# A change to a kernel

A Trainium2 kernel in raw Bass. Each change is traced through the code before it is run; then its result is given, and at the end why.

## The inputs

From the reference program:

~~~python
D_MODEL = 1024
BATCH = 1
SEQ = 256
DEPTH = 1
N_HEADS = 8
QK_NOPE_DIM = 64
QK_ROPE_DIM = 32
V_HEAD_DIM = 64
Q_LORA_RANK = 256
KV_LORA_RANK = 128
ATTN_WIDTH = N_HEADS * V_HEAD_DIM
CONV_WIDTH = 512
CONV_K = 3
N_BRANCH = 2
BRANCH_WIDTH = 512
D_FF = 2816
N_SUB = 3
ROPE_THETA = 10000.0
Q_BLOCK = 128
EPS = 1e-6
IN_COLS = Q_LORA_RANK + KV_LORA_RANK + QK_ROPE_DIM + 3 * CONV_WIDTH + N_BRANCH * D_MODEL
GRID_W = 64
HEAD_DIM_A = 128
N_Q_HEADS_A = 8
N_KV_HEADS_A = 2
HEAD_DIM_B = 64
N_HEADS_PER_DIL = 4
DIL_PAIRS = ((128, 1), (512, 4), (2048, 16))
N_HEADS_B = N_HEADS_PER_DIL * len(DIL_PAIRS)
BAND_BLOCK = 64
N_REL_BUCKETS = 32
REL_MAX_DIST = 1024
D_FF_2 = 4 * D_MODEL
D_PLE = 256
NORM_EPS = 1e-6
NEG_INF = -1e30
SPLIT_SIZES = (
    N_Q_HEADS_A * HEAD_DIM_A,
    N_KV_HEADS_A * HEAD_DIM_A,
    N_KV_HEADS_A * HEAD_DIM_A,
    N_HEADS_B * HEAD_DIM_B,
    N_HEADS_B * HEAD_DIM_B,
    N_HEADS_B * HEAD_DIM_B,
    D_MODEL,
    D_MODEL,
)
def setup_inputs(seed=0):
    out = dict(first_inputs(seed))
    for name, value in second_inputs(seed + 1).items():
        if name != "x":
            out[name + "_2"] = value
    return out
def setup_inputs(seed=0):
    import zlib
    import numpy as np
    out = dict(_drawn_inputs(seed))
    spreads = {}
    factors = {'b_ada': 2.871,
     'q_a_norm': 8.0,
     'kv_a_norm': 8.0,
     'q_norm_nope': 8.0,
     'k_norm_nope': 8.0,
     'q_norm_rope': 8.0,
     'k_norm_rope': 8.0,
     'norm_mix_g_2': 7.644,
     'b_gate_2': 21.684,
     'q_norm_g_2': 8.0,
     'k_norm_g_2': 8.0,
     'norm_ple_g_2': 200.0,
     'norm_mlp_g_2': 5.835,
     'p_2': 3.428,
     'w_ple_gate_2': 4.888,
     'w_ple_2': 3.437}
    for name, (base, spread) in spreads.items():
        noise = np.random.default_rng([zlib.crc32(name.encode()), seed]).standard_normal(out[name].shape)
        drawn = base * np.exp(spread * noise) if base else spread * noise
        out[name] = __import__('jax').numpy.asarray(drawn.astype(out[name].dtype))
    for name, factor in factors.items():
        out[name] = (out[name] * factor).astype(out[name].dtype)
    return out
~~~

## The kernel

This version passes the check below. Parts that the changes do not touch are left out, as marked.

~~~python
from contextlib import ExitStack
import numpy as np
import concourse.bass as bass
from concourse import mybir
from concourse.alu_op_type import AluOpType as ALU
F32, F32R, I32, BF16 = mybir.dt.float32, mybir.dt.float32r, mybir.dt.int32, mybir.dt.bfloat16
FN = mybir.ActivationFunctionType
AXIS = mybir.AxisListType
NR, NS = 4, 4
U = 2048
D, T, NF, NH1 = 1024, 256, 8, 22
EPS = 1e-6
# ... lines 13 to 16 left out
Z_SCALE = -8192.0
# ... lines 18 to 23 left out
def unit_list():
    def tile(m, k, f):
        return (m, k, 128 * f, 128 * (f + 1))
    def chunks(tiles, n=16):
        return [("w", tiles[i:i + n]) for i in range(0, len(tiles), n)]
    def down(m, n, k0=0):
        return [tile(m, k0 + k, f) for f, ks in down_order(n) for k in ks]
# ... lines 31 to 43 left out
    def nat(m, ranges):
        w = sum(b - a for a, b in ranges)
        ks = U // w
        return [("w", [(m, k, a, b) for k in range(k0, k0 + ks) for a, b in ranges]) for k0 in range(0, 8, ks)]
# ... lines 48 to 51 left out
    ws = ffn_up("w13a", range(8, 22)) + chunks(down("w2a", 22))
    out += mix(ws, ada_pairs(16, 8) + ada_pairs(32, 8) + ada_pairs(24, 8) + ada_pairs(40, 8), ADA_1)
    ws = [("w", [tile("win", k, f) for k in range(8) for f in range(2)]),
# ... lines 55 to 66 left out
    ws = ffn_up("w13b", range(22)) + chunks(down("w2b", 22))
    out += mix(ws, ada_pairs(64, 8), ADA_3)
    ws = nat("win2", [(1024, 1536)]) + nat("win2", [(0, 512)]) + nat("win2", [(512, 1024)])
    ws += nat("win2", [(2304, 2816)]) + nat("win2", [(2816, 3072), (2048, 2304)]) + nat("win2", [(1536, 2048)])
    ws += nat("win2", [(3072, 3584)]) + nat("win2", [(3584, 3840)])
    for f in range(8):
        ws += [("w", [tile("win2", k, 30 + f) for k in range(8)] + [tile("woa", k, f) for k in range(8)])]
    ws += chunks([t for f in range(8) for t in [tile("win2", k, 38 + f) for k in range(8)]
                  + [tile("wob", k, f) for k in range(2)]])
    ws += chunks(down("wout2", 8))
    for half in range(2):
# ... lines 78 to 85 stand in the diff
            ("gates", 6), ("gates", 7)]
ADA_1 = [1, 3, 4, 5, 8, 10, 11, 13, 13, 15, 17, 17, 19, 19, 21, 23]
ADA_2 = [0, 4, 4, 4, 13, 14, 15, 19]
ADA_3 = [5, 6, 9, 17]
# ... lines 90 to 101 stand in the diff
    out, at = {}, 0
# ... lines 103 to 107 left out
OR, NROW = offsets(ROWS)
# ... lines 109 to 117 left out
class Issued:
    def __init__(self, ins):
        self.ins = ins
    def then_inc(self, signal, n):
        if self.ins is not None:
            self.ins.then_inc(signal.sem, n)
# ... lines 124 to 126 left out
    def wait_ge(self, signal, value):
        if self.passed.get(signal.name, 0) < value:
            self.passed[signal.name] = value
            if self.e is not None:
                self.e.wait_ge(signal.sem, value)
    def activation(self, o, i, func=FN.Copy, **kw):
        return Issued(self.e and self.e.activation(o, i, func, **kw))
    def tensor_tensor(self, *a):
        return Issued(self.e and self.e.tensor_tensor(*a))
    def tensor_scalar(self, *a, **kw):
        return Issued(self.e and self.e.tensor_scalar(*a, **kw))
    def scalar_tensor_tensor(self, *a):
        return Issued(self.e and self.e.scalar_tensor_tensor(*a))
# ... lines 140 to 149 left out
    def transpose(self, o, i, ident):
        return Issued(self.e and self.e.transpose(o, i, ident))
    def dma_start(self, o, i):
        return Issued(self.e and self.e.dma_start(o, i))
class Turn:
    def __init__(self, ap, before):
        self.ap, self.before = ap, before
# ... lines 157 to 159 left out
    def take(self):
        assert self.free is not None
        turn, self.free = Turn(self.ap, self.free), None
        turn.buf = self
        return turn
def done(turn, *events):
    turn.buf.free = events
class Ring:
    def __init__(self, bufs):
        self.bufs, self.i = bufs, 0
    def take(self):
        for _ in self.bufs:
            self.i += 1
            b = self.bufs[(self.i - 1) % len(self.bufs)]
            if b.free is not None:
                return b.take()
        raise AssertionError("every piece is held")
class Memory:
    def __init__(self, nc, ctx, wts, xt, c_in, pos, cols_in, rows_in, cons_in, cons2_in, relb, pT, scratch, out):
        self.nc, self.ctx = nc, ctx
        self.wts, self.xt, self.c_in, self.pos = wts, xt, c_in, pos
        self.cols_in, self.rows_in, self.cons_in, self.cons2_in = cols_in, rows_in, cons_in, cons2_in
        self.relb, self.pT, self.scratch, self.out = relb, pT, scratch, out
        def sb(name, shape, dt=F32):
            return ctx.enter_context(nc.sbuf_tensor("sb_" + name, shape, dt))
        self.raw = sb("raw", [128, NR, U])
        self.ring = sb("ring", [128, NS, 2, U], F32R)
# ... lines 187 to 193 left out
        self.junk = sb("junk", [128, 1024], BF16)[:, :]
        self.con = sb("con", [128, NCON])
        self.cols = sb("cols", [128, NC_])
        self.rows = sb("rows", [128, 64])
        self.mod = sb("mod", [128, 72])
        self.acol = sb("acol", [128, 24])
        self.gcol = sb("gcol", [128, 24])
        self.bhalf = sb("bhalf", [128, 16])
        self.acc = sb("acc", [128, T])[:, :]
# ... lines 203 to 209 stand in the diff
        self.nqf = sb("nqf", [128, 2, 8])
        self.kf = sb("kf", [128, 2, 2])
        self.smx = sb("smx", [128, 4, 8])
        self.rt = sb("rt", [128, 4, 2, 32])
        self.posi = sb("posi", [128, 2], I32)
        self.posf = sb("posf", [128, 2])
        self.zb = Ring([Buf(sb(f"zb{i}", [128, 2])[:, :]) for i in range(6)])
        self.tmp = Ring([Buf(sb(f"tmp{i}", [128, 512])[:, :]) for i in range(6)])
        self.tq = Ring([Buf(sb(f"tq{i}", [128, T])[:, :]) for i in range(4)])
        self.banks = [Buf(ctx.enter_context(nc.psum_tensor(f"bank{i}", [128, 512], F32))[:, :]) for i in range(8)]
        self.ident, self.ones = self.kc("ident"), self.kc("ones")
# ... lines 221 to 233 left out
    def cc(self, name, i=0, n=1):
        a = OC[name][0] + i
        return self.cols[:, a:a + n]
    def reg(self, kb, n, dt=None):
        assert kb * 256 + n <= RK * 256
        key = (kb, n, dt)
        if key not in self.regs:
            name = f"R{kb}_{n}" + ("" if dt is None else "r")
            self.regs[key] = self.nc.alloc_sbuf_tensor_at(name, [128, n], dt or F32, offset=self.R0 + kb * 1024)
        return self.regs[key][:, :]
# ... lines 244 to 246 left out
    def hk(self, k):
        return self.h[:, 0, k, 0:T], self.h[:, 1, k, 0:T]
# ... lines 249 to 280 left out
        return self.reg(16, 3072).rearrange("p (h k) -> p h k", h=12)
# ... lines 282 to 287 stand in the diff
    return ap.rearrange("p (h d) -> p h d", h=8)
# ... lines 289 to 292 left out
    def up(self, name, *events, by=1):
        s = self.m.sema(name)
        s.n += by
        for ev in events:
            self.m.events[ev] = (name, s.n)
        self.own = s, s.n
        return s, by
    def at(self, *event):
        if event not in self.m.events:
            assert self.e.e is None, event
            return self.m.sema("early"), 0
        name, n = self.m.events[event]
        return self.m.sema(name), n
    def last(self):
        return self.own
    def turn(self, *turns):
        for t in turns:
            for event in t.before:
                self.e.wait_ge(*self.at(*event))
class Plan:
# ... lines 313 to 324 left out
    def add(self, name, *args):
        self.steps.append((name, args))
# ... lines 327 to 340 left out
    def fill(self, n=1):
        for _ in range(0 if self.hold else n):
            self.piece()
# ... lines 344 to 351 left out
    def flush(self):
        while self.pend:
            self.piece()
# ... lines 355 to 365 left out
        for part in range(self.used * 2 // width, -(-(self.used + n) * 2 // width)):
# ... lines 367 to 372 left out
        before = self.tiles
# ... lines 374 to 381 left out
    def mm(self, n, name, *args):
        self.need(n)
        self.add(name, *args)
        self.went(n)
# ... lines 386 to 395 left out
    def square(self, st, f, permuted=False):
# ... lines 397 to 406 left out
    def token_factor(self, st, on_pool=False):
        bank = self.m.banks[7].take()
        self.add("token_sums", st, bank, self.last_square)
        done(self.last_square, ("sums", st))
        self.add("token_factor", st, bank, on_pool)
        return bank
    def x_norm(self, st, on_pool=False):
        bank = self.token_factor(st, on_pool)
        diag = []
        for i in range(2):
            g = self.m.tq.take()
            self.add("diagonal", st, i, g, on_pool)
            diag.append(g)
        return st, bank, diag
    def norm_rows(self, norm, func=FN.Copy):
        st, bank, diag = norm
        for i, g in enumerate(diag):
            self.add("spread", st, i, bank, g)
            done(g, ("spread", st, i))
        self.add("rbc", st, bank, func)
        done(bank, ("rbc", st))
# ... lines 428 to 442 left out
    def glu2(self, st, bk, j, between=None):
        banks = [bk.take(), bk.take()]
# ... lines 445 to 466 left out
    def down(self, st, bk, n, name):
        banks = {}
        for f, ks in down_order(n):
            if f not in banks:
                banks[f] = bk.take()
            for k in ks:
                self.mm(128, name, st, f, k, n, banks[f])
            if ks[-1] == n - 1:
                yield f, banks[f]
    def residual(self, st, f, bank, nst, permuted=False, shift=None):
# ... lines 477 to 487 left out
        B, tq = m.banks, m.tq
# ... lines 489 to 494 left out
        for _ in range(NR):
# ... lines 496 to 509 left out
        norm = self.x_norm("f1")
# ... lines 511 to 513 left out
        bk = [b.take() for b in B]
# ... lines 515 to 536 left out
        ring = Ring(B[0:7])
# ... lines 538 to 551 left out
        for f, bank in self.down("f1", ring, NH1, "down"):
# ... lines 553 to 555 left out
        B, tq, tmp = m.banks, m.tq, m.tmp
        bk = Ring(B[1:4] + B[5:7] + B[0:1])
        self.add("load_mask")
        def project(name, widths, between=None):
# ... lines 560 to 566 left out
        norm = []
# ... lines 568 to 652 left out
        def run(part, sums_at=None):
# ... lines 654 to 660 left out
        bk, A = Ring([B[2]] + B[4:7]), [B[0], B[3], B[1]]
# ... lines 662 to 712 left out
            def turn(h):
                b, p, pt = A[2].take(), p_b.pop(h), tmp.take()
                self.add("turn_1", h, b, p)
                done(p, ("turn_1", h))
                self.add("turned_1", h, b, pt)
                done(b, ("turned_1", h))
                pt_b[h] = pt
# ... lines 720 to 754 left out
        for f, bank in self.down("m1", bk, 8, "down_1"):
# ... lines 756 to 758 left out
        bk = Ring(m.banks[0:7])
        norm = []
# ... lines 761 to 766 left out
        first = self.glu2("f2", bk, 0, begin)
# ... lines 768 to 781 left out
        for f, bank in self.down("f2", bk, NH1, "down"):
# ... lines 783 to 785 left out
        B, tmp, tq = m.banks, m.tmp, m.tq
        bk = Ring(B[0:4])
        norm, made = [], []
# ... lines 789 to 840 left out
            def turn(n):
                b, p, pt = B[6].take(), p_b.pop(n), tmp.take()
                self.add("turn_p" + name, n, b, p)
                done(p, ("turn_p" + name, n))
                self.add("turned_p" + name, n, b, pt)
                done(b, ("turned_p" + name, n))
                pt_b[n] = pt
# ... lines 848 to 912 left out
        def gate(bank, f):
            q = tq.take()
            self.add("gate2_in", f, bank, q)
            self.add("gate2_tanh", f, q)
            self.fill()
            return q
# ... lines 919 to 945 left out
        for f, bank in self.down("m2", bk, 8, "down_2"):
# ... lines 947 to 952 left out
    def mlp(self):
        m = self.m
        bk, tmp, tq = Ring(m.banks[0:7]), m.tmp, m.tq
        self.add("load_p")
        for half in range(2):
            for f in range(0, 16, 2):
# ... lines 959 to 972 left out
                if half == 0 and f == 0:
                    norm = self.x_norm("ml")
                if half == 1 and f == 0:
                    self.add("p_hi")
                    self.fill()
# ... lines 978 to 984 stand in the diff
                self.add("residual_3", half, f, q)
                done(q, ("x", ("ml", half), f))
# ... lines 987 to 1047 stand in the diff
        yield
        for i in (1, 0, 2, 3):
            if 0 <= n - i < 8:
                stages[i](n - i)
class Sync(Program):
# ... lines 1053 to 1060 left out
    def load_c(self):
        m, e = self.m, self.e
        e.dma_start(m.reg(52, 1024)[0:1, :], m.c_in[0:1, :]).then_inc(*self.up("c_in", ("c",), by=16))
    def load_con(self):
        m, e = self.m, self.e
        e.dma_start(m.con[:, :], m.cons_in[:, :]).then_inc(*self.up("con_in", ("con",), by=16))
    def load_x(self):
        m, e = self.m, self.e
        e.dma_start(m.x[:, 0:4, :], m.xt[:, 0:4, :]).then_inc(*self.up("x0_in", ("x_in", 0), by=16))
# ... lines 1070 to 1091 left out
    def load_tables(self):
# ... lines 1093 to 1102 left out
        e.dma_start(m.reg(50, 128), m.relb[:, :]).then_inc(*self.up("rel_in", ("rel",), by=16))
    def bias_store(self):
# ... lines 1105 to 1107 left out
        e.dma_start(dst, m.reg(51, 512)[0:12, :].unsqueeze(1).to_broadcast([12, 64, 512])).then_inc(
            *self.up("scratch_out", ("scratch",), by=16))
    def load_bias(self, t):
# ... lines 1111 to 1116 left out
        rows = m.scratch[:, 0:64 * 764].rearrange("h (m w) -> m h w", w=764)
        for i in range(2):
            s = 255 - 2 * t - i
            e.dma_start(m.bias()[64 * i:64 * i + 64, :, :], rows[:, :, s:s + 256]).then_inc(
                *self.up(f"bias{i}_in", ("bias", t, i), by=16))
    def load_p(self):
# ... lines 1123 to 1133 stand in the diff
        e.wait_ge(*self.at("out", 1))
        e.wait_ge(*self.at("scratch"))
class Tensor(Program):
    def run(self):
        steps = {"spread_c": self.spread_c, "token_sums": self.token_sums, "spread": self.spread, "up": self.up_tile,
                 "up2": self.up2, "down": self.down, "down_1": self.down_1, "down_2": self.down_2,
                 "down_3": self.down_3, "project": self.project, "c_sums": self.c_sums, "queries": self.queries,
                 "keys": self.keys, "turn_heads": self.turn_heads, "scores_1": self.scores_1, "turn_1": self.turn_1,
                 "pv_1": self.pv_1, "branch": self.branch, "bias_table": self.bias_table, "natural": self.natural,
# ... lines 1143 to 1149 stand in the diff
                steps[name](*args)
    def weights(self, n):
        m, e = self.m, self.e
        if self.cur is None:
            self.cur, self.used = self.w, 0
        s, a = self.cur % NS, self.used
        width = m.widths[m.wunits[self.cur]]
        for part in range(a * 2 // width, -(-(a + n) * 2 // width)):
            e.wait_ge(*self.at("lo", self.cur, part))
        return m.ring[:, s, 0, a:a + n], m.ring[:, s, 1, a:a + n]
    def went(self, ins, n, *events):
        self.used += n
        if self.used == self.m.widths[self.m.wunits[self.cur]]:
            events += (("used", self.cur),)
            self.cur, self.w = None, self.w + 1
        if events:
            ins.then_inc(*self.up("products", *events))
    def product(self, o, w, x, start, stop):
        e = self.e
        e.matmul(o, w[0], x[0], start, False)
        e.matmul(o, w[0], x[1], False, False)
        return e.matmul(o, w[1], x[0], False, stop)
    def tile(self, o, x, start, stop, *events):
        w = self.weights(128)
        self.went(self.product(o, w, x, start, stop), 128, *events)
# ... lines 1175 to 1211 left out
    def down(self, st, f, k, n, bank):
        e = self.e
        if k == 0:
            self.turn(bank)
        e.wait_ge(*self.at("hid", st, k))
        self.tile(bank.ap[:, 0:T], self.m.pair(2 * k), k == 0, k == n - 1, *([("down", st, f)] if k == n - 1 else []))
# ... lines 1218 to 1229 left out
        self.tile(bank.ap[:, 0:T], self.m.pair(2 * k), k == 0, k == n - 1, *([("down", st, f)] if k == n - 1 else []))
# ... lines 1231 to 1235 left out
        self.tile(bank.ap[:, 0:T], self.m.hid2(k), k == 0, k == n - 1, *([("down", half, f)] if k == n - 1 else []))
# ... lines 1237 to 1243 left out
        ins = self.product(banks[i].ap[0:n, 0:T + 2], w, self.m.hk2(k), k == 0, k == 7)
# ... lines 1245 to 1318 left out
        for part in range(2):
# ... lines 1320 to 1391 left out
    def scores_b(self, n, *banks):
# ... lines 1393 to 1398 left out
        for g in range(3):
            i = 2 * g + a
            for side, b in enumerate(banks):
# ... lines 1402 to 1404 left out
                ins = e.matmul(o, m.QB()[rows, i, 128 * t:128 * t + 128], k, g == 0, True)
        ins.then_inc(*self.up("scoresB_ready", ("scores_B", n)))
    def turn_pb(self, n, b, p):
# ... lines 1408 to 1410 left out
        for i in range(4):
            ins = e.transpose(b.ap[:, 128 * i:128 * i + 128], p.ap[:, 128 * i:128 * i + 128], m.ident)
        ins.then_inc(*self.up("pB_turned", ("turn_pB", n)))
    def pv_b(self, n, o_bank, pts):
# ... lines 1415 to 1422 left out
        for i in range(4):
            v = m.vB(i if i < 2 else t)
            for side, pt in enumerate(pts):
                s = 2 * a + side + (0 if i < 2 else 4 * (i - 1))
                ins = e.matmul(o_bank.ap[64 * side:64 * side + 64, c:c + 128], v[:, 64 * s:64 * s + 64],
# ... lines 1428 to 1447 left out
    def up_3(self, half, f, k, i, bank):
        e = self.e
        if k == 0 and i == 0:
            self.turn(bank)
# ... lines 1452 to 1478 stand in the diff
        i = 8 * SUB[st] + f
        return m.acol[:, i:i + 1]
    return m.cc({"m2": "mix_g", "ml": "mlp_g", "pl": "ple_g"}[st], f)
def hx_tiles(m, st, f, permuted):
    src, (hi, lo) = m.x[:, f, :], m.hk(f)
    return (perm(src), classes(hi), classes(lo)) if permuted else (src, hi, lo)
B_PARTS = {"kB0": [("k", 0, 4)], "kqB": [("k", 4, 2), ("q", 4, 2)], "qB0": [("q", 0, 4)]}
class Scalar(Program):
    def run(self):
        steps = {"hi": self.hi, "silu_c": self.silu_c, "square_0": self.square_0, "rbc": self.rbc, "h_hi": self.h_hi,
# ... lines 1489 to 1497 left out
                 "vA_out": self.va_out, "qA_square": self.qa_square, "turned_2": self.turned_2, "exp_A": self.exp_a,
# ... lines 1499 to 1505 stand in the diff
                steps[name](*args)
    def hi(self, i, w):
        m, e = self.m, self.e
        e.wait_ge(*self.at("unit", i))
        if w >= NS:
            e.wait_ge(*self.at("used", w - NS))
        for p in range(2):
            a, b = m.half(w, p)
            e.activation(m.ring[:, w % NS, 0, a:b], m.raw[:, i % NR, a:b]).then_inc(
                *self.up("weights_hi", ("hi", w, p)))
    def silu_c(self, i, bank):
        m, e = self.m, self.e
        e.wait_ge(*self.at("spread_c", i))
        e.activation(m.csil[:, 512 * i:512 * i + 512], bank.ap, FN.Silu).then_inc(*self.up("c_silu", ("csil", i)))
    def square_0(self, f):
        m, e = self.m, self.e
        e.wait_ge(*self.at("x_in", f // 4))
        e.activation(m.reg(36 + f, 256), m.x[:, f, :], FN.Square).then_inc(*self.up("squares", ("square", "f1", f)))
    def square(self, st, f, b, permuted):
        m, e = self.m, self.e
        e.wait_ge(*self.at("x", X_OF[st], f))
# ... lines 1527 to 1535 left out
    def rbc(self, st, bank, func):
# ... lines 1537 to 1545 left out
    def hx_hi(self, st, f, permuted):
        m, e = self.m, self.e
        src, hi, _ = hx_tiles(m, st, f, permuted)
# ... lines 1549 to 1551 left out
        e.activation(hi, src, scale=gain_of(m, st, f)).then_inc(*self.up("h_hi", ("hx_hi", st, f)))
# ... lines 1553 to 1609 left out
        e.activation(xs.ap, xs.ap, FN.Identity, bias=zx.ap[:, 0:1]).then_inc(*self.up("conv_xs", ("conv_xs", i)))
# ... lines 1611 to 1646 left out
        e.activation(m.v1(t), v_b.ap, scale=m.nf[:, 0, 2 + t:3 + t]).then_inc(*self.up("qkv_out", ("v_out", t)))
# ... lines 1648 to 1700 left out
        e.activation(s.ap, s.ap, FN.Silu, bias=zb.ap[:, 0:1]).then_inc(*self.up("silu", ("gate_silu", st, j)))
# ... lines 1702 to 1751 left out
        at = 0
        for kind, _, n in B_PARTS[what]:
# ... lines 1754 to 1767 left out
        e.activation(p.ap, s.ap, FN.Exp, scale=-1.0, bias=m[:, 2:3], accum_out=m[:, 4:5]).then_inc(
            *self.up("exp", ("exp_B", n)))
# ... lines 1770 to 1780 left out
    def gate2_tanh(self, f, q):
# ... lines 1782 to 1784 left out
        e.activation(q.ap, q.ap, FN.Tanh, scale=0.5, bias=m.bhalf[:, f:f + 1]).then_inc(
# ... lines 1786 to 1790 left out
    def relu(self, half, f, bank, a):
# ... lines 1792 to 1794 left out
        e.activation(a.ap, bank.ap, FN.Relu).then_inc(*self.up("relu", ("relu", half, f)))
# ... lines 1796 to 1801 left out
    def p_hi(self):
# ... lines 1803 to 1825 stand in the diff
    return (m.qnat(t) if n == 0 else m.knat(t))[:, :, 0:64], 64
class Elementwise(Program):
    def tt(self, o, a, b, op, *events):
        self.e.tensor_tensor(o, a, b, op).then_inc(*self.up(self.steps_done, *events))
    def ts(self, o, a, s1, op0, s2=None, op1=None, *events):
        if op1 is None:
            self.e.tensor_scalar(o, a, s1, None, op0).then_inc(*self.up(self.steps_done, *events))
        else:
            self.e.tensor_scalar(o, a, s1, s2, op0, op1).then_inc(*self.up(self.steps_done, *events))
    def rope(self, o, x, C, S, n, half, w, a, b, read, ready):
        e = self.e
        size, shape = n * w * 2 * half, [128, n, w, half]
        def part(ap, i):
# ... lines 1839 to 1841 left out
        def rows(ap):
# ... lines 1843 to 1849 left out
    def diagonal_of(self, st, i, g, s):
# ... lines 1851 to 1854 left out
        e.tensor_scalar(g.ap[:, 0:128], m.ident, m.nst[:, 1, i:i + 1], 1.0 / s, ALU.mult, ALU.mult).then_inc(
            *self.up("diagonal_" + self.steps_done, ("diagonal", st, i)))
class Vector(Elementwise):
    steps_done = "vector_own"
    def run(self):
        steps = {"ada": self.ada, "lo": self.lo, "sum_squares_0": self.sum_squares_0, "sum_squares": self.sum_squares,
# ... lines 1861 to 1875 left out
                 "biased_B": self.biased_b, "normal_B": self.normal_b, "o_lo_B": self.o_lo_b,
# ... lines 1877 to 1885 stand in the diff
                steps[name](*args)
# ... lines 1887 to 1897 left out
    def lo(self, i, w, p):
# ... lines 1899 to 1901 left out
        e.tensor_tensor(m.ring[:, w % NS, 1, a:b], m.raw[:, i % NR, a:b], m.ring[:, w % NS, 0, a:b].bitcast(F32),
                        ALU.subtract).then_inc(*self.up("weights_lo", ("lo", w, p)))
    def sum_squares_0(self, f):
        m, e = self.m, self.e
        e.wait_ge(*self.at("square", "f1", f))
# ... lines 1907 to 1915 left out
    def token_factor(self, st, bank, on_pool):
# ... lines 1917 to 1924 left out
    def rsqrt(self, v, z, a, event):
# ... lines 1926 to 1958 left out
        hi, lo = m.hk(k)
# ... lines 1960 to 1969 left out
        hi, lo = self.m.pair(2 * j)
# ... lines 1971 to 1978 left out
        e.tensor_copy(m.posf[:, :], m.posi[:, :]).then_inc(*self.up("vector_own"))
# ... lines 1980 to 1989 left out
        for _ in range(4):
# ... lines 1991 to 1996 left out
            e.scalar_tensor_tensor(r, n, -p, r if i else ang, ALU.mult, ALU.add).then_inc(*self.up("vector_own"))
# ... lines 1998 to 2016 left out
            e.scalar_tensor_tensor(S[:, :, 0:16], t3(s), -1.0, w2, ALU.mult, ALU.mult).then_inc(*self.up("vector_own"))
# ... lines 2018 to 2032 left out
        src, hi, lo = hx_tiles(m, st, f, permuted)
# ... lines 2034 to 2064 left out
        hi, lo = self.m.pair(16 + 2 * i)
# ... lines 2066 to 2108 left out
        hi, lo = self.m.pair(2 * n)
# ... lines 2110 to 2115 left out
        e.tensor_tensor(q.ap, bank.ap[:, 0:T], m.rbc, ALU.mult).then_inc(*self.up("gate_in", ("gate_in", f, i)))
# ... lines 2117 to 2187 left out
        hi, lo = self.m.pair(28 + 2 * hp)
        e.wait_ge(*self.at("o_hi_1", hp))
        e.tensor_tensor(lo, bank.ap[:, 0:T], hi.bitcast(F32), ALU.subtract).then_inc(*self.up("o_lo", ("o_1", hp)))
    def gated(self, f, bank, g):
        e = self.e
        self.turn(g)
        e.wait_ge(*self.at("gate", f, 1))
        e.wait_ge(*self.at("branch", f))
        e.scalar_tensor_tensor(g.ap, self.m.gates1(f), 1.0, bank.ap, ALU.add, ALU.mult).then_inc(
            *self.up("gated", ("gated", f)))
# ... lines 2198 to 2204 left out
        hi, lo = self.m.pair(8 + 2 * f)
# ... lines 2206 to 2329 left out
        hi, lo = self.m.pair(2 * h)
# ... lines 2331 to 2366 left out
        e.tensor_tensor(q.ap, bank.ap[:, 0:T], m.rbc, ALU.mult).then_inc(*self.up("gate_in", ("gate2_in", f)))
# ... lines 2368 to 2383 left out
    def sum_lo_2(self, f, p):
        e = self.e
        hi, lo = self.m.pair(2 * f)
# ... lines 2387 to 2405 left out
    def p_lo(self):
        m, e = self.m, self.e
        hi, lo = m.p_pair()
        e.wait_ge(*self.at("p_hi"))
        e.tensor_tensor(lo, m.reg(32, 512), hi.bitcast(F32), ALU.subtract).then_inc(*self.up("p_lo", ("p_lo",)))
    def down_scaled(self, half, f, bank, q):
        m, e = self.m, self.e
        self.turn(q)
        e.wait_ge(*self.at("rbc", "ml"))
        e.wait_ge(*self.at("down", half, f))
        e.tensor_tensor(q.ap, bank.ap[:, 0:T], m.rbc, ALU.mult).then_inc(
            *self.up("down_scaled", ("down_scaled", half, f)))
    def residual_3(self, half, f, q):
        m, e = self.m, self.e
        e.wait_ge(*self.at("down_scaled", half, f))
# ... lines 2421 to 2457 stand in the diff
        steps = {"token_factor": self.token_factor, "diagonal": self.diagonal, "c_factors": self.c_factors}
# ... lines 2459 to 2461 left out
    def rsqrt(self, v, z, a, event):
# ... lines 2463 to 2473 left out
    def token_factor(self, st, bank, on_pool):
        m, e = self.m, self.e
        if on_pool:
            e.wait_ge(*self.at("variance", st))
            self.rsqrt(m.nst[:, 0, :], m.nst[:, 1, :], m.nst[:, 2, :], ("factor", st))
# ... lines 2479 to 2560 left out
def host_layout(v):
# ... lines 2562 to 2576 left out
    at = 0
    for _, blocks in units:
# ... lines 2579 to 2585 left out
    def col(a):
        return a.reshape(-1, 128).T
    ones = np.ones(64, f)
    cols = {
# ... lines 2590 to 2598 stand in the diff
    def feat(a):
        return np.ascontiguousarray(a.T.reshape(-1, 128, a.shape[0]).transpose(1, 0, 2))
# ... lines 2601 to 2606 left out
def kernel(**inputs):
# ... lines 2608 to 2611 left out
    args = [nc.dram_tensor(n, a.shape, mybir.dt.from_np(a.dtype), kind="ExternalInput").ap() for n, a in arrays.items()]
    args.append(nc.dram_tensor("scratch", (12, 64 * 768), F32, kind="Internal").ap())
    args.append(nc.dram_tensor("out", (2, 128, D), F32, kind="ExternalOutput").ap())
# ... lines 2615 to 2617 left out
~~~

## The check

Each version is built for the chip and then run in the instruction-level simulator with its race detector on. The run must end, and the outputs must be finite and agree with the reference within bounds. A version can fail by a data race, a semaphore race, a deadlock, NaN or inf, wrong values, a read of memory that it has not written, or a refusal by the build. The simulator fills memory that was never written with NaN and refuses most reads of bytes that still belong to an earlier tile.

## Change 1, to the kernel above

~~~diff
--- before.py
+++ after.py
@@ -78,8 +78,8 @@
         for f in range(0, 16, 2):
             ws += [("w", [tile("ff1", k, 16 * half + f + i) for k in range(8) for i in range(2)])]
         ws += chunks(down("ff2", 16, 16 * half))
-    ws += chunks([t for f in range(8) for t in [tile("wple", k, f) for k in range(2)]
-                  + [tile("wpg", k, f) for k in range(8)]])
+    for a in (0, 512):
+        ws += [("w", [("wple", k, a, a + 512) for k in range(2)])] + nat("wpg", [(a, a + 512)])
     return out + ws
 M1_ORDER = [("conv_in", 1), ("conv_in", 0), ("qkv", 0), ("conv_out", 0), ("conv_in", 2), ("conv_in", 3),
             ("conv_out", 2), ("gates", 1), ("gates", 2), ("gates", 0), ("gates", 3), ("gates", 4), ("gates", 5),
@@ -90,12 +90,13 @@
 PACE, AHEAD, KEEP = 4, 3, 2
 TAKE_AFTER = (1, 2, 3)
 SUMS_AT = (1, 3)
+PLE_PARTS = [(0, 0, 512, 2), (1, 0, 512, 2), (0, 512, 1024, 3), (1, 512, 768, 3), (1, 768, 1024, 4)]
 STEP_1, STEP_A, STEP_B = 7, 11, 12
 HEADS_AT, KEYS_AT, ATTENTION_AT = (17, 20), 34, 42
 TURN_K, TURN_Q, TURN_B = (20, 10), (13, 7), (3, 10)
 COLS = [("b_ada", 72), ("norm_w", 24), ("q_a", 2), ("kv_a", 1), ("wq", 1), ("wk", 1), ("conv", 12), ("b_gate", 16),
-        ("mix_g", 8), ("mlp_g", 8), ("ple_g", 8), ("fin_g", 8)]
-ROWS = [("q_rope", 32), ("k_rope", 32), ("q_g", 128), ("k_g", 128)]
+        ("mix_g", 8), ("mlp_g", 8), ("ple_g", 8)]
+ROWS = [("q_rope", 32), ("k_rope", 32), ("q_g", 128), ("k_g", 128), ("fin_g", 1024)]
 CONS = [("ident", 128), ("ones", 128), ("invn", 4), ("invh", 48), ("invf", 16)]
 CONS2 = [("mask", 256), ("axc", 256), ("axs", 256), ("onehot", 512), ("band", 512)]
 def offsets(table):
@@ -203,7 +204,7 @@
         self.rbc = sb("rbc", [128, T])[:, :]
         self.st_v, self.st_z, self.st_a = (sb(n, [128, 48])[:, :] for n in ("st_v", "st_z", "st_a"))
         self.nst = sb("nst", [128, 3, 2])
-        self.finw = sb("finw", [128, 8])
+        self.fst = sb("fst", [128, 2, 8])
         self.rc = sb("rc", [128, 3, 2])
         self.wqk = sb("wqk", [128, 2])
         self.nf = sb("nf", [128, 2, 4])
@@ -282,6 +283,12 @@
     def hid2(self, k):
         w = self.reg(2 * (k // 2 * 2), 1024, F32R)[:, 512 * (k % 2):512 * (k % 2) + 512]
         return w[:, 0:T], w[:, T:2 * T]
+    def xn(self, t):
+        return self.reg(38 + 4 * t, 1024)
+    def result(self, t):
+        return self.reg(8 + 4 * t, 1024)
+    def fin_row(self):
+        return self.reg(46, 1024)
     def p_pair(self):
         return self.reg(34, 512, F32R), self.reg(36, 512, F32R)
 def by_head(ap):
@@ -978,7 +985,7 @@
                     self.add("p_lo")
                 if half == 0 and f == 2:
                     self.norm_rows(norm, FN.Square)
-            for f, bank in self.down(half, bk, 16, "down_3"):
+            for f, bank in self.down(half, Ring(m.banks[0:4]) if half else bk, 16, "down_3"):
                 q = tq.take()
                 self.add("down_scaled", half, f, bank, q)
                 done(bank, ("down_scaled", half, f))
@@ -987,61 +994,71 @@
                 if half:
                     self.hold = f >= 6
                     self.hx("pl", f)
-                    self.square("pl", f)
                     self.hold = False
+                    if f == 1:
+                        self.x_banks = [b.take() for b in m.banks[4:8]]
+                    if f:
+                        self.turn_x(f - 1)
+    def turn_x(self, f):
+        for t in range(2):
+            self.add("turn_x", f, t, self.x_banks[f // 4 * 2 + t])
+        if f % 4 == 3:
+            for t in range(2):
+                b = self.x_banks[f // 4 * 2 + t]
+                self.add("x_square", t, f // 4, b)
+                self.add("x_out", t, f // 4, b)
+                done(b, ("x_out", t, f // 4), ("x_square", t, f // 4))
     def ple(self):
         m = self.m
-        B, tq = m.banks, m.tq
-        bk = Ring(B[0:4])
-        turned = [[B[4].take(), B[5].take()], [B[6].take(), None]]
+        B, tmp = m.banks, m.tmp
+        def embed(c):
+            banks = [b.take() for b in (B[0:2], B[4:6])[c]]
+            for k in range(2):
+                self.mm(512, "embed", c, k, banks)
+            return banks
+        def gated(n, e_bank, g_bank):
+            q = tmp.take()
+            self.add("ple_tanh", n, g_bank, q)
+            self.add("ple_gated", n, e_bank, q)
+            self.add("residual_4", n, q)
+            done(q, ("residual_4", n))
+        first = embed(0)
+        self.turn_x(NF - 1)
+        self.add("ple_factor")
         self.add("final_gain")
-        def product(f, between=None):
-            bank = bk.take()
-            for k in range(2):
-                self.mm(128, "embed", f, k, bank)
-            for k in range(8):
-                self.mm(128, "embed_gate", f, k, bank)
-                if between:
-                    between(k)
-            return bank
-        def gate(f, bank):
-            q = tq.take()
-            self.add("ple_in", f, bank, q)
-            self.add("ple_tanh", f, q)
-            return q
-        def evac(f, bank, q):
-            self.fill()
-            self.add("ple_gated", f, bank, q)
-            done(bank, ("ple_gated", f))
-            self.add("residual_4", f, q)
-            done(q, ("x", "pl", f))
-            self.square("fi", f)
-            self.add("final_scaled", f)
-        def turn(f):
-            for t in range(2):
-                self.add("turn_out", f, t, turned[f // 4][t])
-        first = product(0)
-        norm = self.x_norm("pl")
-        second = product(1)
-        third = product(2, lambda k: self.norm_rows(norm) if k == 0 else None)
-        firsts = [first, second, third]
-        gates = [gate(f, b) for f, b in enumerate(firsts)]
-        for f in range(3):
-            evac(f, firsts[f], gates[f])
-        for f in range(3, NF):
-            bank = product(f)
-            for i in ((), (0, 1, 2), (3,), (4,), (5,))[f - 3]:
-                turn(i)
-            evac(f, bank, gate(f, bank))
-            if f == 3:
-                bk = Ring(B[0:3])
-                turned[1][1] = B[3].take()
-        turn(6)
-        self.token_factor("fi")
-        turn(7)
-        for i in range(2):
-            self.add("final", i, turned)
-            self.add("store", i)
+        gates = [b.take() for b in B[2:4]]
+        for k in range(8):
+            self.mm(512, "embed_gate", k, gates)
+        for t in range(2):
+            gated(t, first[t], gates[t])
+            self.add("final_square", t)
+            self.add("final_scaled", t)
+        second = embed(1)
+        gates = [b.take() for b in B[6:8]]
+        self.need(U)
+        self.flush()
+        for k in range(8):
+            self.add("last_gate", 2, k, gates[0])
+        gated(2, second[0], gates[0])
+        self.add("final_square", 2)
+        self.add("final_scaled", 2)
+        for k in range(8):
+            self.add("last_gate", 3, k, gates[1])
+        gated(3, second[1], gates[1])
+        self.add("final_square", 3)
+        self.add("final_factor", 0)
+        for k in range(8):
+            self.add("last_gate", 4, k, gates[1])
+        gated(4, second[1], gates[1])
+        self.add("final", 0)
+        self.add("store", 0)
+        self.add("final_square", 4)
+        self.add("final_factor", 1)
+        self.add("final", 1)
+        self.add("store", 1)
+        self.went(U)
+        self.need(U)
+        self.went(U)
         self.add("end")
 def in_steps(*stages):
     for n in range(11):
@@ -1123,11 +1140,15 @@
         m, e = self.m, self.e
         e.wait_ge(*self.at("x", "m2", 7))
         e.dma_start(m.reg(32, 512), m.pT[:, :]).then_inc(*self.up("p_in", ("p",), by=16))
+        a, b = OR["fin_g"]
+        e.dma_start(m.fin_row(), m.rows_in[0:1, a:b].to_broadcast([128, 1024])).then_inc(
+            *self.up("gain_in", ("fin_row",), by=16))
     def store(self, i):
         m, e = self.m, self.e
         e.wait_ge(*self.at("final_low", i))
-        e.wait_ge(*self.at("final_high", i))
-        e.dma_start(m.out[i, :, :], m.reg(8 + 4 * i, 1024)).then_inc(*self.up(f"out{i}_out", ("out", i), by=16))
+        if i:
+            e.wait_ge(*self.at("final_high", i))
+        e.dma_start(m.out[i, :, :], m.result(i)).then_inc(*self.up(f"out{i}_out", ("out", i), by=16))
     def end(self):
         e = self.e
         e.wait_ge(*self.at("out", 0))
@@ -1143,7 +1164,8 @@
                  "turn_2": self.turn_2, "scores_A": self.scores_a, "turn_pA": self.turn_pa, "pv_A": self.pv_a,
                  "scores_B": self.scores_b, "turn_pB": self.turn_pb, "pv_B": self.pv_b, "gate_a": self.gate_a,
                  "out_a": self.out_a, "gate_b": self.gate_b, "out_b": self.out_b, "up_3": self.up_3,
-                 "embed": self.embed, "embed_gate": self.embed_gate, "turn_out": self.turn_out}
+                 "embed": self.embed, "embed_gate": self.embed_gate, "turn_x": self.turn_x,
+                 "last_gate": self.last_gate}
         self.w, self.cur, self.used = 0, None, 0
         for name, args in self.plan.steps:
             if name in steps:
@@ -1452,27 +1474,50 @@
         e.wait_ge(*self.at("h", "ml", k))
         self.tile(bank.ap[:, T * i:T * i + T], self.m.hk(k), k == 0 and i == 0, k == 7,
                   *([("up_3", half, f)] if k == 7 and i == 1 else []))
-    def embed(self, f, k, bank):
+    def embed(self, c, k, banks):
         m, e = self.m, self.e
         if k == 0:
+            self.turn(*banks)
+        e.wait_ge(*self.at("p_lo"))
+        w = self.weights(512)
+        for t in range(2):
+            p = [a[:, T * k + 128 * t:T * k + 128 * t + 128] for a in m.p_pair()]
+            ins = self.product(banks[t].ap, p, w, k == 0, k == 1)
+        self.went(ins, 512, *([("embed", c)] if k == 1 else []))
+    def embed_gate(self, k, banks):
+        m, e = self.m, self.e
+        if k == 0:
+            self.turn(*banks)
+        e.wait_ge(*self.at("h", "pl", k))
+        w = self.weights(512)
+        for t in range(2):
+            h = [a[:, 128 * t:128 * t + 128] for a in m.hk(k)]
+            ins = self.product(banks[t].ap, h, w, k == 0, k == 7)
+        self.went(ins, 512, *([("ple", 0), ("ple", 1)] if k == 7 else []))
+    def last_gate(self, n, k, bank):
+        m, e = self.m, self.e
+        t, a, b, _ = PLE_PARTS[n]
+        if k == 0 and n != 4:
             self.turn(bank)
-        e.wait_ge(*self.at("p_lo"))
-        ph, pl = m.p_pair()
-        self.tile(bank.ap[:, T:2 * T], (ph[:, T * k:T * k + T], pl[:, T * k:T * k + T]), k == 0, k == 1)
-    def embed_gate(self, f, k, bank):
-        e = self.e
-        e.wait_ge(*self.at("h", "pl", k))
-        self.tile(bank.ap[:, 0:T], self.m.hk(k), False, k == 7, *([("embed", f)] if k == 7 else []))
-    def turn_out(self, f, t, b):
+        w = self.w + k // 4
+        for part in range(2):
+            e.wait_ge(*self.at("lo", w, part))
+        c = 512 * (k % 4) + a - 512
+        ws = [m.ring[:, w % NS, i, c:c + b - a] for i in range(2)]
+        h = [x[:, 128 * t:128 * t + 128] for x in m.hk(k)]
+        ins = self.product(bank.ap[:, a - 512:b - 512], h, ws, k == 0 and n != 4, k == 7)
+        if k == 7:
+            ins.then_inc(*self.up("products", ("ple", n)))
+    def turn_x(self, f, t, b):
         m, e = self.m, self.e
         if f % 4 == 0:
             self.turn(b)
-        e.wait_ge(*self.at("final_scaled", f))
+        e.wait_ge(*self.at("x", ("ml", 1), f))
         c = 128 * (f % 4)
-        e.transpose(b.ap[:, c:c + 128], m.reg(f, 256)[:, 128 * t:128 * t + 128], m.ident).then_inc(
-            *self.up("out_turned", ("turn_out", f, t)))
-X_OF = {"m1": "f1", "f2": "m1", "m2": "f2", "ml": "m2", "pl": ("ml", 1), "fi": "pl"}
-NORM_BEFORE = {"m1": "f1", "f2": "m1", "m2": "f2", "ml": "m2", "pl": "ml", "fi": "pl"}
+        e.transpose(b.ap[:, c:c + 128], m.x[:, f, 128 * t:128 * t + 128], m.ident).then_inc(
+            *self.up("x_turned", ("turn_x", f, t)))
+X_OF = {"m1": "f1", "f2": "m1", "m2": "f2", "ml": "m2", "pl": ("ml", 1)}
+NORM_BEFORE = {"m1": "f1", "f2": "m1", "m2": "f2", "ml": "m2"}
 SUB = {"f1": 0, "m1": 1, "f2": 2}
 def gain_of(m, st, f):
     if st in ("m1", "f2"):
@@ -1499,7 +1544,8 @@
                  "turned_pA": self.turned_pa, "o_hi_A": self.o_hi_a, "B_out": self.b_out, "vB_out": self.vb_out,
                  "exp_B": self.exp_b, "turned_pB": self.turned_pb, "o_hi_B": self.o_hi_b,
                  "gate2_tanh": self.gate2_tanh, "sum_hi_2": self.sum_hi_2, "relu": self.relu, "hid2_hi": self.hid2_hi,
-                 "p_hi": self.p_hi, "ple_tanh": self.ple_tanh, "final_scaled": self.final_scaled,
+                 "p_hi": self.p_hi, "ple_tanh": self.ple_tanh, "x_square": self.x_square, "x_out": self.x_out,
+                 "final_square": self.final_square,
                  "final": self.final}
         for name, args in self.plan.steps:
             if name in steps:
@@ -1803,23 +1849,44 @@
         m, e = self.m, self.e
         e.wait_ge(*self.at("p"))
         e.activation(m.p_pair()[0], m.reg(32, 512)).then_inc(*self.up("p_hi", ("p_hi",)))
-    def ple_tanh(self, f, q):
-        e = self.e
-        e.wait_ge(*self.at("ple_in", f))
-        e.activation(q.ap, q.ap, FN.Tanh, scale=0.5).then_inc(*self.up("gate_tanh", ("ple_tanh", f)))
-    def final_scaled(self, f):
-        m, e = self.m, self.e
-        if f < 7:
-            e.wait_ge(*self.at("final_gain"))
-            e.wait_ge(*self.at("x", "pl", f))
-            e.activation(m.reg(f, 256), m.x[:, f, :], scale=m.finw[:, f:f + 1]).then_inc(
-                *self.up("final_scaled", ("final_scaled", f)))
-    def final(self, i, turned):
-        m, e = self.m, self.e
-        e.wait_ge(*self.at("factor", "fi"))
-        e.wait_ge(*self.at("turn_out", 7, 1))
-        e.activation(m.reg(8 + 4 * i, 1024)[:, 0:512], turned[0][i].ap, scale=m.nst[:, 1, i:i + 1]).then_inc(
-            *self.up("final_low", ("final_low", i)))
+    def x_square(self, t, h, b):
+        m, e = self.m, self.e
+        e.wait_ge(*self.at("turn_x", 4 * h + 3, t))
+        if h:
+            e.wait_ge(*self.at("x_square", t, 0))
+        e.activation(m.junk[:, 512 * t:512 * t + 512], b.ap, FN.Square, accum_out=m.fst[:, t, h:h + 1]).then_inc(
+            *self.up("squares", ("x_square", t, h)))
+    def x_out(self, t, h, b):
+        m, e = self.m, self.e
+        e.activation(m.xn(t)[:, 512 * h:512 * h + 512], b.ap).then_inc(*self.up("x_out", ("x_out", t, h)))
+    def ple_tanh(self, n, bank, q):
+        m, e = self.m, self.e
+        t, a, b, _ = PLE_PARTS[n]
+        self.turn(q)
+        e.wait_ge(*self.at("ple_factor"))
+        e.wait_ge(*self.at("ple", n))
+        e.activation(q.ap[:, 0:b - a], bank.ap[:, a % 512:a % 512 + b - a], FN.Tanh, scale=m.fst[:, t, 6:7]).then_inc(
+            *self.up("gate_tanh", ("ple_tanh", n)))
+    def final_square(self, n):
+        m, e = self.m, self.e
+        t, a, b, c = PLE_PARTS[n]
+        e.wait_ge(*self.at("residual_4", n))
+        if n < 2:
+            e.wait_ge(*self.at("x_square", n, 1))
+        else:
+            e.wait_ge(*self.at("final_square", n - 2))
+        j = 512 * (n % 2)
+        e.activation(m.junk[:, j:j + b - a], m.xn(t)[:, a:b], FN.Square, accum_out=m.fst[:, t, c:c + 1]).then_inc(
+            *self.up("squares", ("final_square", n)))
+    def final(self, t):
+        m, e = self.m, self.e
+        n = 512 if t else 1024
+        e.wait_ge(*self.at("final_scaled", t))
+        if t == 0:
+            e.wait_ge(*self.at("final_scaled", 2))
+        e.wait_ge(*self.at("final_factor", t))
+        o = m.result(t)[:, 0:n]
+        e.activation(o, o, scale=m.nst[:, 1, t:t + 1]).then_inc(*self.up("final_low", ("final_low", t)))
 def head_part(m, n, t):
     if n == 1:
         return by_head(m.qrs()[:, 256 * t:256 * t + 256]), 32
@@ -1877,9 +1944,9 @@
                  "gate2_in": self.gate2_in, "gated_a": self.gated_a, "gated_b": self.gated_b, "sum_2": self.sum_2,
                  "sum_lo_2": self.sum_lo_2, "residual_2": self.residual_2, "relu_square": self.relu_square,
                  "hid2_lo": self.hid2_lo, "p_lo": self.p_lo, "down_scaled": self.down_scaled,
-                 "residual_3": self.residual_3, "final_gain": self.final_gain, "ple_in": self.ple_in,
+                 "residual_3": self.residual_3, "final_gain": self.final_gain, "ple_factor": self.ple_factor,
                  "ple_gated": self.ple_gated, "residual_4": self.residual_4, "final_scaled": self.final_scaled,
-                 "final": self.final}
+                 "final_factor": self.final_factor, "final": self.final}
         self.junk_done = None
         for name, args in self.plan.steps:
             if name in steps:
@@ -2421,37 +2488,71 @@
         e.tensor_tensor(m.x[:, f, :], m.x[:, f, :], q.ap, ALU.add).then_inc(*self.up("x", ("x", ("ml", half), f)))
     def final_gain(self):
         m, e = self.m, self.e
-        e.tensor_scalar(m.finw[:, :], m.cc("fin_g", 0, 8), 1.0 / Z_SCALE, None, ALU.mult).then_inc(
-            *self.up("final_gain", ("final_gain",)))
-    def ple_in(self, f, bank, q):
-        m, e = self.m, self.e
-        self.turn(q)
-        e.wait_ge(*self.at("rbc", "pl"))
-        e.wait_ge(*self.at("embed", f))
-        e.tensor_tensor(q.ap, bank.ap[:, 0:T], m.rbc, ALU.mult).then_inc(*self.up("gate_in", ("ple_in", f)))
-    def ple_gated(self, f, bank, q):
-        e = self.e
-        e.wait_ge(*self.at("ple_tanh", f))
-        e.scalar_tensor_tensor(q.ap, q.ap, 1.0, bank.ap[:, T:2 * T], ALU.add, ALU.mult).then_inc(
-            *self.up("gated", ("ple_gated", f)))
-    def residual_4(self, f, q):
-        m, e = self.m, self.e
-        e.wait_ge(*self.at("ple_gated", f))
-        e.scalar_tensor_tensor(m.x[:, f, :], q.ap, 0.5, m.x[:, f, :], ALU.mult, ALU.add).then_inc(
-            *self.up("x", ("x", "pl", f)))
-    def final_scaled(self, f):
-        m, e = self.m, self.e
-        if f == 7:
+        e.wait_ge(*self.at("fin_row"))
+        self.ts(m.fin_row(), m.fin_row(), 1.0 / Z_SCALE, ALU.mult, None, None, ("final_gain",))
+    def ple_factor(self):
+        m, e = self.m, self.e
+        v, z, a = m.nst[:, 0, :], m.nst[:, 1, :], m.nst[:, 2, :]
+        for t in range(2):
+            for h in range(2):
+                e.wait_ge(*self.at("x_square", t, h))
+        self.tt(v, m.fst[:, :, 0], m.fst[:, :, 1], ALU.add)
+        e.wait_ge(*self.last())
+        self.ts(v, v, 1.0 / D, ALU.mult, EPS, ALU.add)
+        e.wait_ge(*self.last())
+        self.rsqrt(v, z, a, ("factor", "pl"))
+        e.wait_ge(*self.last())
+        self.ts(m.fst[:, :, 6], z, 0.5 / Z_SCALE, ALU.mult, None, None, ("ple_factor",))
+    def ple_gated(self, n, bank, q):
+        e = self.e
+        t, a, b, _ = PLE_PARTS[n]
+        e.wait_ge(*self.at("embed", a // 512))
+        e.wait_ge(*self.at("ple_tanh", n))
+        o = q.ap[:, 0:b - a]
+        e.scalar_tensor_tensor(o, o, 1.0, bank.ap[:, a % 512:a % 512 + b - a], ALU.add, ALU.mult).then_inc(
+            *self.up("gated", ("ple_gated", n)))
+    def residual_4(self, n, q):
+        m, e = self.m, self.e
+        t, a, b, _ = PLE_PARTS[n]
+        x = m.xn(t)[:, a:b]
+        e.wait_ge(*self.at("x_out", t, a // 512))
+        e.wait_ge(*self.at("ple_gated", n))
+        e.scalar_tensor_tensor(x, q.ap[:, 0:b - a], 0.5, x, ALU.mult, ALU.add).then_inc(
+            *self.up("x", ("residual_4", n)))
+    def final_scaled(self, n):
+        m, e = self.m, self.e
+        t, a, b, _ = PLE_PARTS[n]
+        e.wait_ge(*self.at("final_gain"))
+        e.wait_ge(*self.at("residual_4", n))
+        e.tensor_tensor(m.result(t)[:, a:b], m.xn(t)[:, a:b], m.fin_row()[:, a:b], ALU.mult).then_inc(
+            *self.up("last_scaled", ("final_scaled", n)))
+    def final_factor(self, t):
+        m, e = self.m, self.e
+        f, (v, z, a) = m.fst[:, t, :], (m.nst[:, i, t:t + 1] for i in range(3))
+        e.wait_ge(*self.at("ple_factor"))
+        e.wait_ge(*self.at("final_square", t))
+        if t == 0:
+            self.ts(f[:, 5:6], f[:, 2:3], 1.0 / D, ALU.mult, EPS, ALU.add)
+        else:
+            e.wait_ge(*self.at("final_square", 3))
+            self.tt(f[:, 5:6], f[:, 2:3], f[:, 3:4], ALU.add)
+            e.wait_ge(*self.last())
+            self.ts(f[:, 5:6], f[:, 5:6], 1.0 / D, ALU.mult, EPS, ALU.add)
+        e.wait_ge(*self.last())
+        e.wait_ge(*self.at("final_square", 4 if t else 2))
+        c = PLE_PARTS[4 if t else 2][3]
+        e.scalar_tensor_tensor(v, f[:, c:c + 1], 1.0 / D, f[:, 5:6], ALU.mult, ALU.add).then_inc(
+            *self.up("vector_own"))
+        e.wait_ge(*self.last())
+        self.rsqrt(v, z, a, ("final_factor", t))
+    def final(self, t):
+        m, e = self.m, self.e
+        if t:
             e.wait_ge(*self.at("final_gain"))
-            e.wait_ge(*self.at("x", "pl", f))
-            e.tensor_scalar(m.reg(f, 256), m.x[:, f, :], m.finw[:, f:f + 1], None, ALU.mult).then_inc(
-                *self.up("last_scaled", ("final_scaled", f)))
-    def final(self, i, turned):
-        m, e = self.m, self.e
-        e.wait_ge(*self.at("factor", "fi"))
-        e.wait_ge(*self.at("turn_out", 7, 1))
-        e.tensor_scalar(m.reg(8 + 4 * i, 1024)[:, 512:1024], turned[1][i].ap, m.nst[:, 1, i:i + 1], None,
-                        ALU.mult).then_inc(*self.up("final_high", ("final_high", i)))
+            e.wait_ge(*self.at("final_factor", t))
+            e.scalar_tensor_tensor(m.result(t)[:, 512:1024], m.xn(t)[:, 512:1024], m.nst[:, 1, t:t + 1],
+                                   m.fin_row()[:, 512:1024], ALU.mult, ALU.mult).then_inc(
+                *self.up("final_high", ("final_high", t)))
 class Gpsimd(Elementwise):
     steps_done = "pool_own"
     def run(self):
@@ -2590,9 +2691,9 @@
         "b_ada": col(v["b_ada"]), "norm_w": col(v["norm_w"]), "q_a": col(v["q_a_norm"]), "kv_a": col(v["kv_a_norm"]),
         "wq": col(np.concatenate([v["q_norm_nope"][0], ones])), "wk": col(np.concatenate([v["k_norm_nope"][0], ones])),
         "conv": col(v["conv_w"]), "b_gate": col(v["b_gate_2"]), "mix_g": col(v["norm_mix_g_2"]),
-        "mlp_g": col(v["norm_mlp_g_2"]), "ple_g": col(v["norm_ple_g_2"]), "fin_g": col(v["final_norm_g_2"]),
+        "mlp_g": col(v["norm_mlp_g_2"]), "ple_g": col(v["norm_ple_g_2"]),
     }
-    rows = [v["q_norm_rope"], v["k_norm_rope"], v["q_norm_g_2"], v["k_norm_g_2"]]
+    rows = [v["q_norm_rope"], v["k_norm_rope"], v["q_norm_g_2"], v["k_norm_g_2"], v["final_norm_g_2"]]
     rel = np.zeros((128, 128), f)
     rel[0:32, 0:12] = v["rel_bias_2"]
     one, two = host_constants()
~~~

### Trace

1. Hunks in order.
- `unit_list`: the tail becomes, per 512-column half, one `wple` unit (2 x 512 = 1024 wide) and two `wpg` units (4 x 512 = 2048 wide).
- Tables: adds `PLE_PARTS`; moves `fin_g` from columns to `ROWS`.
- Memory: `finw` becomes `fst` [128,2,8]; adds `xn` at kb 38-45, `result` at 8-15 and `fin_row` at 46-49.
- `mlp`: the half-1 down uses banks 0-3; banks 4-7 receive transposed x; `square("pl")` goes.
- `ple`: new plan with embed banks 0,1 then 4,5 and gate banks 2,3 then 6,7.
- Sync: `fin_row` DMA on `gain_in`; `store(0)` waits only on `final_low`.
- Tensor: `embed`, `embed_gate`, `last_gate`, `turn_x`.
- Scalar: `x_square`, `x_out`, `ple_tanh`, `final_square`, `final`.
- Vector: `final_gain`, `ple_factor`, `ple_gated`, `residual_4`, `final_scaled`, `final_factor`, `final`.
- Host: final gain goes to rows.

2. Weights. `nat` with width 512 gives `ks = 4`, so each wpg half has k 0-3 and k 4-7 in two 2048-wide units. For `embed`, k=0 waits part 0 of the 1024-wide unit and k=1 waits part 1. `last_gate` uses `w = self.w + k // 4` and `c = 512 * (k % 4) + a - 512`: n=2, k=0 gives 0; n=3, k=5 gives 512 in the second unit; n=4, k=7 gives 1792, ending at 2048. Both `lo` parts are waited for. The last unit W-1 reuses the slot of W-5, which is the first unit of gate half 0 and is released by `went` there. The final two `self.went(U)` calls only advance the plan. The indices agree.

3. Regions. Does `fin_row` or `xn` overwrite live data? `hid2` ends at kb 31, the p source is 32-33 and `p_pair` is 34-37. `xn(0)` is 38-41, `xn(1)` 42-45 and `fin_row` 46-49. The DMA follows `x` m2 7, the last residual of that phase; some older users of those kilobytes are in left-out lines. `result` at 8-15 overlaps hid2 k=4..7, but `final_scaled` follows `residual_4`, back through `("ple", n)`, `h` pl 7 and `x (ml,1) 7` to the last down product. The overlap is ordered.

4. Transposes. Half-1 down takes only banks 0-3; at f=1 banks 4-7 are taken. `turn_x(0)` waits on x 0 and writes columns 0:128 of banks 4 and 5; `turn_x(3)` completes them; `turn_x(4)` starts 6 and 7; `turn_x(7)` closes them. `x_square(t, h)` waits on `("turn_x", 4h+3, t)` before reading. `x_out` follows it on Scalar with that wait already passed, and both events release the bank. Each bank is full before any read, so no overlap occurs here.

5. Junk slices. x_square(t,0) then (t,1) wait on each other; final_square 0 and 1 wait on x_square(n,1); 2, 3 and 4 wait on 0, 1 and 2, whose slices are 0, 512 and 0. All same-slice writes in the new tail are ordered. `accum_out` columns: t=0 uses 0,1,2,3; t=1 uses 0,1,2,3,4; columns 5 and 6 are scratch. Every column is written before it is read.

6. Arithmetic. `ple_factor` forms the mean of squares plus EPS, then z, then 0.5/Z_SCALE times z as the tanh scale. `final_factor(0)` sums columns 2 and 3; `final_factor(1)` sums 2, 3 and 4. The z factor's scale cancels against `fin_row * 1/Z_SCALE`. `final(0)` on Scalar waits for `final_scaled` 0 and 2 and covers all 1024 columns. `final(1)` splits: Scalar multiplies 0:512 after `final_scaled(1)`; Vector computes 512:1024 from `xn(1)`, after its own `final_factor`, which needs final_square 3 and 4 and so residuals 3 and 4. `store(0)` needs only `final_low`. Values hold.

7. Matmul shapes. `product(banks[t].ap, p, w, ...)` has a stationary operand of 128 columns and a moving one of 512 columns, writing 512 fp32, exactly one bank. Each output bank has one group except bank 7.

8. Bank 7. The plan gives n=3 and n=4 the same bank: `self.add("last_gate", 3, k, gates[1])`, then `gated(3, second[1], gates[1])`, then `self.add("last_gate", 4, k, gates[1])`. For n=4, k=0 the start argument is `k == 0 and n != 4`, false. Does this read stale accumulation? n=3 k=0 starts the group and clears the written bits of the whole bank, then sets columns 0:256. Columns 256:512 have clear bits, so n=4 overwrites and then accumulates. Per the Trainium skill, "PSUM — Partial Sum Buffer", a first matmul clears the full 2 KiB bank's bits and a later one without it overwrites where clear. The values are right.

9. Is n=4 ordered after Scalar's read of n=3? At n=3, k=7, `ins.then_inc(*self.up("products", ("ple", n)))` fires. Scalar's `ple_tanh(3)` waits on exactly that and reads `bank.ap[:, 0:256]` of bank 7. Tensor's next steps are `last_gate(4, 0..7)`. Its waits: `if k == 0 and n != 4: self.turn(bank)` is skipped; the only others are `lo` for units W-2 and W-1, already passed in n=2. No wait names `ple_tanh` 3. So 24 matmuls of 256 columns go into columns 256:512 of bank 7 while Scalar reads columns 0:256 of the same bank on all 128 partitions.

10. Do disjoint columns save it? That skill page states that a TensorE write and a ScalarE read of one bank and quadrant collide even at disjoint columns, and that guarding must be by bank and quadrant. Both accesses span all four quadrants. Could the reader come first by another path? Its start requires n=3's last product, immediately after which Tensor issues n=4 without any stop. No path orders them.

11. Other engine pairs. The embed bank 5 is read by Vector for n=3 and n=4, with no later Tensor write. Banks 2 and 3: Tensor finishes before Scalar reads, and they are not reused. Of the `last_gate` parts, bank 6 is only n=2's. Bank 7's turn at n=3 waits on x_out and x_square. Only bank 7's second group is unguarded.

12. Weighing: weights, regions, sums and waits hold as printed; the one open fault is the Tensor write of part 4 against Scalar's tanh read of part 3 in bank 7, present on every run because nothing stands between them. The forecast is a PSUM bank conflict reported as a data race. The remaining doubt is whether the detector keys on the bank or only on bytes.

Verdict before the run: it fails with a data race (chance of passing: 33 in 100).

### Result

The version failed with a data race.

~~~text
PsumBankConflict: PSUM bank conflict (core 0): Activation READ(bank7) and the earlier PE WRITE(bank7) both use PSUM bank 7, partitions 0-31, and nothing orders them: the earlier instruction is PE instruction #7570 and engine Activation is only synchronized with PE instructions through #7551.
Prior Instruction I-8964 :  PE Matmult out=[dt.float32@bank7_set+256:[[512, 128], [1, 256]]] in=[dt.float32r@sb_ring_set+5376:[[16384, 128], [1, 256]], dt.float32r@sb_h_set+1676:[[4128, 128], [1, 128]]] start_tensor_calc=False stop_tensor_calc=False tile_size=(128, 128) tile_position=(0, 0) 
Current Instruction I-10610 : ACT Activation wait:S[products]>=204 out=[dt.float32@sb_tmp1_set:[[512, 128], [1, 256]]] in=[dt.float32@bank7_set:[[512, 128], [1, 256]], 0, dt.float32@sb_fst_set+14:[[16, 128], [1, 1]], 0] func=ActivationFunctionType.Tanh  update:S[gate_tanh]++1
~~~

## Trying a fix

Step 9 found it: `ple_tanh(3)` waits `products` >= 204, PE #7551, and reads bank7 columns 0:256, while #7570, the first product of part 4's k=6, writes from column 256. Part 4 needs a Tensor wait on `("ple_tanh", 3)` before k=0. No printed sibling has the slip.

~~~diff
--- before.py
+++ after.py
@@ -1498,5 +1498,7 @@
         m, e = self.m, self.e
         t, a, b, _ = PLE_PARTS[n]
-        if k == 0 and n != 4:
+        if k == 0 and n == 4:
+            e.wait_ge(*self.at("ple_tanh", 3))
+        elif k == 0:
             self.turn(bank)
         w = self.w + k // 4
~~~

All 24 products of part 4 now follow Scalar's only read of part 3 in bank 7. No cycle arises: `ple_tanh(3)` needs `("ple", 3)`, issued earlier, and nothing of part 4. The later `gate_tanh` increment follows `("ple", 4)`, hence the new wait. Written bits and the omitted start stay as they were. The remaining risk is a fault in the last steps, such as the left-out `rsqrt` on single columns; their printed waits and columns recount cleanly. Chance of passing: 90 in 100.

The patched version passed the check.

The run confirms that Tensor lacked an order after Scalar's read of part 3; the patched version was not run on a chip. The wait cures the fault and keeps the shared bank and the skipped start flag. It gives up the overlap of part 4's first products with that read. The plan could instead give part 4 bank 2 or 3, released after the tanh of part 0 or 1 that reads it, with a turn and a start of its own; no run of that is shown.

## Why change 1 failed

The deciding rule is in the Trainium skill, "PSUM — Partial Sum Buffer": two engines must not use one bank and quadrant at once, even at disjoint columns. Before the change each product took its own bank through the turn at `k == 0` in `embed`, and Vector read it only after the last matmul there. By that page a chip is harmed as well where the two accesses meet in time: `PSUM_COLLISION`, with colliding readers mostly getting wrong data. No chip run is shown.

The trace in hindsight. Steps 9 and 10 decided it, and both hold: no wait stood between part 3's tanh and part 4's matmuls, and disjoint columns do not help. Step 8 rightly closed the accumulation question, since the skipped start flag gives correct sums; the patched version keeps that flag and passes. Step 12's doubt, whether the detector keys on the bank or on bytes, is settled: it names bank 7 although the two column ranges are disjoint. Step 5 says that `x_square(t,0)` and `(t,1)` wait on each other; only the second waits, on the first, and that is enough for their order. Step 3 left some older users of the new regions to left-out lines, and step 6 relied on the unprinted body of `rsqrt`; the patched version keeps both and passes.

To carry over. When two accumulation groups are packed into column halves of one PSUM bank, check that another engine's read of the first half in the same quadrants is ordered against the second group: either the group's first matmul waits for the read, or the read waits for the group's last matmul; a start flag that keeps the sums right orders nothing.
